# Rescheduling the tail of the gated recurrence: the last block's gate matmuls, the last gelu tile and the final output product

A Trainium2 kernel in raw Bass, reviewed for correctness before it was run.

## The reference

~~~python
import jax, jax.numpy as jnp
from jax import lax
import numpy as np
D_MODEL = 1024
BATCH = 1
SEQ = 1024
DEPTH = 2
N_META = 16
CONV_CH = 512
CONV_K = 31
ATT_HEADS = 8
HEAD_DIM = 64
ATT_WIDTH = ATT_HEADS * HEAD_DIM
IDX_HEADS = 8
IDX_DIM = 64
TOPK_MAX = 256
Q_BLOCK = 128
ROPE_THETA = 10000.0
AB_SPLIT_WIDTHS = (CONV_CH, CONV_CH, ATT_WIDTH, ATT_WIDTH, ATT_WIDTH, IDX_HEADS * IDX_DIM, IDX_DIM, IDX_HEADS)
RNN_WIDTH = 1280
RNN_BLOCKS = 10
RNN_BLOCK_W = RNN_WIDTH // RNN_BLOCKS
RNN_CONV_K = 4
RG_C = 8.0
N_GROUPS = 4
EXPERTS_PER_GROUP = 8
N_EXPERTS = N_GROUPS * EXPERTS_PER_GROUP
TOP_K_INNER = 2
D_EXPERT = 512
EXPERT_BLOCK = 128
LN_EPS = 1e-5
DN_ALPHA = (2 * DEPTH) ** 0.25
DN_BETA = (8 * DEPTH) ** -0.25
N_EVEN = (DEPTH + 1) // 2
N_ODD = DEPTH // 2
kernel_name = 'hybrid_conv_dsa_rglru_hmoe'
def layer_norm(x, g, b):
    xf = x.astype(jnp.float32)
    mu = jnp.mean(xf, axis=-1, keepdims=True)
    var = jnp.mean(jnp.square(xf - mu), axis=-1, keepdims=True)
    y = (xf - mu) * lax.rsqrt(var + LN_EPS) * g.astype(jnp.float32) + b.astype(jnp.float32)
    return y.astype(x.dtype)
def causal_depthwise_conv(x, w, b):
    width, ch = w.shape
    y = lax.conv_general_dilated(x, w[:, None, :].astype(x.dtype), window_strides=(1,),
                                 padding=[(width - 1, 0)], dimension_numbers=('NWC', 'WIO', 'NWC'),
                                 feature_group_count=ch)
    return y + b.astype(x.dtype)
def rope(t, pos):
    d = t.shape[-1]
    half = d // 2
    inv_freq = ROPE_THETA ** (-2.0 * jnp.arange(half, dtype=jnp.float32) / d)
    ang = pos.astype(jnp.float32)[:, None] * inv_freq[None, :]
    cos = jnp.cos(ang)[None, :, None, :]
    sin = jnp.sin(ang)[None, :, None, :]
    t1 = t[..., :half].astype(jnp.float32)
    t2 = t[..., half:].astype(jnp.float32)
    return jnp.concatenate([t1 * cos - t2 * sin, t1 * sin + t2 * cos], axis=-1).astype(t.dtype)
def sparse_index_attention(q, k, v, qi, ki, wi, topk):
    bsz, length = q.shape[:2]
    n_blocks = -(-length // Q_BLOCK)
    padded = n_blocks * Q_BLOCK
    def pad(t):
        return jnp.pad(t, [(0, 0), (0, padded - length)] + [(0, 0)] * (t.ndim - 2))
    q, k, v, qi, ki, wi = (pad(t) for t in (q, k, v, qi, ki, wi))
    key_pos = jnp.arange(padded)
    ki32 = ki.astype(jnp.float32)
    take = jax.vmap(lambda t, i: t[i])
    def to_blocks(t):
        return jnp.moveaxis(t.reshape((bsz, n_blocks, Q_BLOCK) + t.shape[2:]), 1, 0)
    def block(args):
        qb, qib, wib, qpos = args
        logits = jnp.einsum('bqhd,bsd->bqhs', qib.astype(jnp.float32), ki32) * (IDX_DIM ** -0.5)
        score = jnp.einsum('bqhs,bqh->bqs', jax.nn.relu(logits), wib.astype(jnp.float32))
        score = jnp.where((key_pos[None, :] <= qpos[:, None])[None], score, -jnp.inf)
        _, idx = lax.top_k(score, topk)
        valid = idx <= qpos[None, :, None]
        k_sel = take(k, idx)
        v_sel = take(v, idx)
        s = jnp.einsum('bqhd,bqkhd->bqhk', qb.astype(jnp.float32), k_sel.astype(jnp.float32)) * (HEAD_DIM ** -0.5)
        p = jax.nn.softmax(jnp.where(valid[:, :, None, :], s, -jnp.inf), axis=-1)
        return jnp.einsum('bqhk,bqkhd->bqhd', p, v_sel.astype(jnp.float32)).astype(qb.dtype)
    out = lax.map(block, (to_blocks(q), to_blocks(qi), to_blocks(wi), key_pos.reshape(n_blocks, Q_BLOCK)))
    return jnp.moveaxis(out, 0, 1).reshape(bsz, padded, ATT_HEADS, HEAD_DIM)[:, :length]
def conv_sparse_attn_mixer(h, pos, n_keys, w_in, conv_w, conv_b, ln_g, ln_b, w_out):
    bsz, length, _ = h.shape
    offsets = np.cumsum(AB_SPLIT_WIDTHS)[:-1].tolist()
    a_val, a_gate, q, k, v, qi, ki, wi = jnp.split(h @ w_in, offsets, axis=-1)
    a = a_val * jax.nn.sigmoid(a_gate)
    a = jax.nn.silu(layer_norm(causal_depthwise_conv(a, conv_w, conv_b), ln_g, ln_b))
    q = rope(q.reshape(bsz, length, ATT_HEADS, HEAD_DIM), pos)
    k = rope(k.reshape(bsz, length, ATT_HEADS, HEAD_DIM), pos)
    v = v.reshape(bsz, length, ATT_HEADS, HEAD_DIM)
    qi = rope(qi.reshape(bsz, length, IDX_HEADS, IDX_DIM), pos)
    ki = rope(ki[:, :, None, :], pos)[:, :, 0]
    wi = wi * (IDX_HEADS ** -0.5)
    topk = min(TOPK_MAX, n_keys // 4)
    o = sparse_index_attention(q, k, v, qi, ki, wi, topk).reshape(bsz, length, ATT_WIDTH)
    return jnp.concatenate([a, o], axis=-1) @ w_out
def rg_lru(xr, w_a, b_a, w_x, b_x, lam):
    bsz, length, width = xr.shape
    xb = xr.reshape(bsz, length, RNN_BLOCKS, RNN_BLOCK_W)
    r = jax.nn.sigmoid(jnp.einsum('blnc,ncd->blnd', xb, w_a).reshape(bsz, length, width) + b_a).astype(jnp.float32)
    i = jax.nn.sigmoid(jnp.einsum('blnc,ncd->blnd', xb, w_x).reshape(bsz, length, width) + b_x).astype(jnp.float32)
    log_a = -RG_C * r * jax.nn.softplus(-lam.astype(jnp.float32))
    a = jnp.exp(log_a)
    u = jnp.sqrt(-jnp.expm1(2.0 * log_a)) * (i * xr.astype(jnp.float32))
    def combine(left, right):
        a1, b1 = left
        a2, b2 = right
        return a1 * a2, a2 * b1 + b2
    _, hs = lax.associative_scan(combine, (a, u), axis=1)
    return hs.astype(xr.dtype)
def rglru_mixer(h, w_in, conv_w, conv_b, w_a, b_a, w_x, b_x, lam, w_out):
    gate, xr = jnp.split(h @ w_in, 2, axis=-1)
    xr = causal_depthwise_conv(xr, conv_w, conv_b)
    y = rg_lru(xr, w_a, b_a, w_x, b_x, lam)
    return (jax.nn.gelu(gate) * y) @ w_out
def grouped_expert_ffn(xf, eid, w_gate, w_up, w_down):
    n_tok, d = xf.shape
    n_pairs = eid.shape[0]
    n_exp = w_gate.shape[0]
    order = jnp.argsort(eid)
    e_sorted = eid[order]
    counts = jnp.bincount(eid, length=n_exp)
    padded = (counts + EXPERT_BLOCK - 1) // EXPERT_BLOCK * EXPERT_BLOCK
    start = jnp.cumsum(counts) - counts
    pend = jnp.cumsum(padded)
    pstart = pend - padded
    dest = (pstart[e_sorted] + jnp.arange(n_pairs) - start[e_sorted]).astype(jnp.int32)
    n_blocks = -(-(n_pairs + n_exp * (EXPERT_BLOCK - 1)) // EXPERT_BLOCK)
    cap = n_blocks * EXPERT_BLOCK
    tok = jnp.full((cap,), n_tok, jnp.int32).at[dest].set((order // TOP_K_INNER).astype(jnp.int32))
    block_expert = jnp.minimum(jnp.searchsorted(pend, jnp.arange(n_blocks) * EXPERT_BLOCK, side='right'), n_exp - 1)
    x_pad = jnp.concatenate([xf, jnp.zeros((1, d), xf.dtype)], axis=0)
    xb = x_pad[tok].reshape(n_blocks, EXPERT_BLOCK, d)
    def run(args):
        xblk, e = args
        return (jax.nn.silu(xblk @ w_gate[e]) * (xblk @ w_up[e])) @ w_down[e]
    yb = lax.map(run, (xb, block_expert)).reshape(cap, d)
    slot_of_pair = jnp.zeros((n_pairs,), jnp.int32).at[order].set(dest)
    return yb[slot_of_pair]
def hierarchical_moe(h, wg, bg, we, be, w_gate, w_up, w_down):
    bsz, length, d = h.shape
    n_tok = bsz * length
    xf = h.reshape(n_tok, d)
    g_prob = jax.nn.softmax((xf @ wg + bg).astype(jnp.float32), axis=-1)
    g_p, g_idx = lax.top_k(g_prob, 1)
    e_logits = (xf @ we + be).astype(jnp.float32).reshape(n_tok, N_GROUPS, EXPERTS_PER_GROUP)
    e_logits = jnp.take_along_axis(e_logits, g_idx[:, :, None], axis=1)[:, 0]
    e_top, e_idx = lax.top_k(e_logits, TOP_K_INNER)
    gate = g_p * jax.nn.softmax(e_top, axis=-1)
    expert = (g_idx * EXPERTS_PER_GROUP + e_idx).reshape(-1)
    y_pairs = grouped_expert_ffn(xf, expert, w_gate, w_up, w_down).reshape(n_tok, TOP_K_INNER, d)
    y = jnp.einsum('nkd,nk->nd', y_pairs, gate.astype(y_pairs.dtype))
    return y.reshape(bsz, length, d)
def setup_inputs(seed: int = 0) -> dict:
    key = jax.random.key(seed)
    it = iter(jax.random.split(key, 32))
    def nrm(shape, scale):
        return jax.random.normal(next(it), shape, jnp.float32) * scale
    in_ab = int(sum(AB_SPLIT_WIDTHS))
    a0 = jax.random.uniform(next(it), (N_ODD, RNN_WIDTH), jnp.float32, minval=0.9, maxval=0.999)
    s = a0 ** (1.0 / RG_C)
    lam = jnp.log(s) - jnp.log1p(-s)
    return {
        'x': nrm((BATCH, SEQ, D_MODEL), 1.0),
        'meta_tokens': nrm((N_META, D_MODEL), 1.0),
        'ab_w_in': nrm((N_EVEN, D_MODEL, in_ab), D_MODEL ** -0.5),
        'ab_conv_w': nrm((N_EVEN, CONV_K, CONV_CH), CONV_K ** -0.5),
        'ab_conv_b': nrm((N_EVEN, CONV_CH), 0.02),
        'ab_ln_g': 1.0 + nrm((N_EVEN, CONV_CH), 0.02),
        'ab_ln_b': nrm((N_EVEN, CONV_CH), 0.02),
        'ab_w_out': nrm((N_EVEN, CONV_CH + ATT_WIDTH, D_MODEL), (CONV_CH + ATT_WIDTH) ** -0.5 * DN_BETA),
        'c_w_in': nrm((N_ODD, D_MODEL, 2 * RNN_WIDTH), D_MODEL ** -0.5),
        'c_conv_w': nrm((N_ODD, RNN_CONV_K, RNN_WIDTH), RNN_CONV_K ** -0.5),
        'c_conv_b': nrm((N_ODD, RNN_WIDTH), 0.02),
        'c_gate_a_w': nrm((N_ODD, RNN_BLOCKS, RNN_BLOCK_W, RNN_BLOCK_W), RNN_BLOCK_W ** -0.5),
        'c_gate_a_b': nrm((N_ODD, RNN_WIDTH), 0.02),
        'c_gate_x_w': nrm((N_ODD, RNN_BLOCKS, RNN_BLOCK_W, RNN_BLOCK_W), RNN_BLOCK_W ** -0.5),
        'c_gate_x_b': nrm((N_ODD, RNN_WIDTH), 0.02),
        'c_lambda': lam,
        'c_w_out': nrm((N_ODD, RNN_WIDTH, D_MODEL), RNN_WIDTH ** -0.5 * DN_BETA),
        'moe_router_group_w': nrm((DEPTH, D_MODEL, N_GROUPS), D_MODEL ** -0.5),
        'moe_router_group_b': nrm((DEPTH, N_GROUPS), 0.01),
        'moe_router_expert_w': nrm((DEPTH, D_MODEL, N_EXPERTS), D_MODEL ** -0.5),
        'moe_router_expert_b': nrm((DEPTH, N_EXPERTS), 0.01),
        'moe_w_gate': nrm((DEPTH, N_EXPERTS, D_MODEL, D_EXPERT), D_MODEL ** -0.5),
        'moe_w_up': nrm((DEPTH, N_EXPERTS, D_MODEL, D_EXPERT), D_MODEL ** -0.5),
        'moe_w_down': nrm((DEPTH, N_EXPERTS, D_EXPERT, D_MODEL), D_EXPERT ** -0.5 * DN_BETA),
        'ln_mix_g': 1.0 + nrm((DEPTH, D_MODEL), 0.02),
        'ln_mix_b': nrm((DEPTH, D_MODEL), 0.02),
        'ln_ffn_g': 1.0 + nrm((DEPTH, D_MODEL), 0.02),
        'ln_ffn_b': nrm((DEPTH, D_MODEL), 0.02),
    }
def reference(x, meta_tokens, ab_w_in, ab_conv_w, ab_conv_b, ab_ln_g, ab_ln_b, ab_w_out,
              c_w_in, c_conv_w, c_conv_b, c_gate_a_w, c_gate_a_b, c_gate_x_w, c_gate_x_b, c_lambda, c_w_out,
              moe_router_group_w, moe_router_group_b, moe_router_expert_w, moe_router_expert_b,
              moe_w_gate, moe_w_up, moe_w_down, ln_mix_g, ln_mix_b, ln_ffn_g, ln_ffn_b):
    bsz, seq, d = x.shape
    meta = jnp.broadcast_to(meta_tokens[None].astype(x.dtype), (bsz, N_META, d))
    h = jnp.concatenate([meta, x], axis=1)
    pos = jnp.arange(N_META + seq)
    for layer in range(DEPTH):
        j = layer // 2
        if layer % 2 == 0:
            m = conv_sparse_attn_mixer(h, pos, seq, ab_w_in[j], ab_conv_w[j], ab_conv_b[j],
                                       ab_ln_g[j], ab_ln_b[j], ab_w_out[j])
        else:
            m = rglru_mixer(h, c_w_in[j], c_conv_w[j], c_conv_b[j], c_gate_a_w[j], c_gate_a_b[j],
                            c_gate_x_w[j], c_gate_x_b[j], c_lambda[j], c_w_out[j])
        h = layer_norm(DN_ALPHA * h + m, ln_mix_g[layer], ln_mix_b[layer])
        f = hierarchical_moe(h, moe_router_group_w[layer], moe_router_group_b[layer],
                             moe_router_expert_w[layer], moe_router_expert_b[layer],
                             moe_w_gate[layer], moe_w_up[layer], moe_w_down[layer])
        h = layer_norm(DN_ALPHA * h + f, ln_ffn_g[layer], ln_ffn_b[layer])
    return h[:, N_META:]
_drawn_inputs = setup_inputs
def setup_inputs(seed=0):
    import zlib
    import numpy as np
    out = dict(_drawn_inputs(seed))
    spreads = {}
    factors = {'ab_conv_b': 4.657,
     'ab_ln_g': 6.657,
     'ab_ln_b': 7.095,
     'c_gate_a_b': 33.95,
     'c_gate_x_b': 8.0,
     'moe_router_group_b': 6.628,
     'moe_router_expert_b': 7.085}
    for name, (base, spread) in spreads.items():
        noise = np.random.default_rng([zlib.crc32(name.encode()), seed]).standard_normal(out[name].shape)
        drawn = base * np.exp(spread * noise) if base else spread * noise
        out[name] = __import__('jax').numpy.asarray(drawn.astype(out[name].dtype))
    for name, factor in factors.items():
        out[name] = (out[name] * factor).astype(out[name].dtype)
    return out
~~~

## The kernel before

This version passed the check below.

Parts that the change does not touch are left out, as marked.

~~~python
from contextlib import ExitStack
import numpy as np
import concourse.bass as bass
from concourse import mybir
ALU = mybir.AluOpType
ACT = mybir.ActivationFunctionType
F32 = mybir.dt.float32
F32R = mybir.dt.float32r
BF16 = mybir.dt.bfloat16
I32 = mybir.dt.int32
U32 = mybir.dt.uint32
X = mybir.AxisListType.X
P = 128
D = 1024
KC = D // P
META = 16
SEQ = 1024
T = META + SEQ
TP = 1044
TC = TP // 3
NB = 1 + SEQ // P
CONV_CH, CONV_K = 512, 31
CT = CONV_CH // P
HEADS, HD = 8, 64
TOPK = 256
RNN = 1280
RT = RNN // P
RCONV = 4
NG, EPG, NE = 4, 8, 32
GP = 8
NL = GP + NE
FE = 512
MAXB = -(-(2 * T + NE * (P - 1)) // P)
ALPHA = float(4 ** 0.25)
EPS = 1e-5
NEG = -1.0e30
INDEX_PAIRS = 3
GLU_PAIRS = 4
EARLY_GATES = 2
PAIRS = INDEX_PAIRS + GLU_PAIRS + 4
ROT_PAIRS = PAIRS - GLU_PAIRS
ROT_QI, ROT_KI, ROT_Q, ROT_K = 0, 2, 3, 5
KEY_BITS = 32
RAW = 4
PAIR_TILES = 2 * (4 + GLU_PAIRS - EARLY_GATES)
ROUNDS_AT = [4] + 9 * [1, 2] + [1] + (2 * PAIR_TILES - 19) * [0]
PH = 4
NPH, TPH = T // PH, TP // PH
SHIFTS = -(-(CONV_K + PH - 1) // PH)
CG = CONV_CH * PH // P
GC = P // PH
C_ID, C_TRI, C_ONE, C_CAUSAL, C_I32 = 0, 128, 256, 384, 512
C_I128 = C_I32 + NE
C_IB = C_I128 + P
C_ROW = C_IB + MAXB
C_META = C_ROW + 1
C_PAIR = C_META + 1
C_LOW = C_PAIR + 4 * NB
C_PHASE = C_LOW + 4 * NB
C_ALL = C_PHASE + P
UNUSED = 4096
# ... lines 62 to 78 left out
class Ctx:
# ... lines 80 to 90 left out
    def sb(self, name, shape, dtype=F32, side=None):
        return self.stack.enter_context(self.nc.sbuf_tensor(name, shape, dtype, side=side))
    def ps(self, name, shape):
        return self.stack.enter_context(self.nc.psum_tensor(name, shape, F32))
    def sem(self, name):
        self.sems.append(self.nc.alloc_semaphore(name))
# ... lines 97 to 99 left out
STORE_INC = 4 * 16
RIGHT = "right"
def project_pairs(nc, name, hT_hi, hT_lo, w_d, pair0, loops, act_step, step, last_step, steps, store, extra,
                  weights, beside, beside_act, prefetch, behind_act, behind_pool):
    with Ctx(nc) as c:
# ... lines 105 to 142 left out
        def _(act):
            def split_hi(p, s):
                act.wait_ge(w_loaded[s], 16 * p + 16)
                act.wait_ge(mm_done[s], p)
                act.activation(w_hi[:, s, :], raw[:, s, :], ACT.Copy).then_inc(hi_done[s], 1)
            def take(kind, p, s):
                act.wait_ge(mm_done[s], p + 1)
                act.wait_ge(used, max(p, 1))
                act_step(act, kind, stages[:, p % 2, :, :], ps[s], s, p).then_inc(taken[s], 1)
            for s in range(2):
                act.sem_inc(taken[s], 1)
# ... lines 154 to 165 left out
        def lows_and_steps(eng):
# ... lines 167 to 170 left out
            def work(kind, p, steps0):
# ... lines 172 to 174 left out
                for s in range(2):
                    eng.wait_ge(taken[s], p + 2)
                if kind == 0:
                    eng.wait_ge(stored, p * STORE_INC + STORE_INC)
# ... lines 179 to 197 left out
        def _(dve):
            beside(dve)
            dve.wait_ge(taken[0], n_pairs + 1)
            dve.wait_ge(mm_done[1], n_pairs)
            last_step(dve, stages[:, (n_pairs - 1) % 2, 0, :], ps[1][:, :, 0:TC], n_pairs - 1).then_inc(finished, 1)
            dve.wait_ge(finished, 1)
        @block.tensor
        def _(pe):
            with pe.Fori(0, n_pairs) as p:
                for s in range(2):
                    pe.wait_ge(lo_done[s], p + 1)
                    pe.wait_ge(taken[s], p + 1)
                    for j in range(3):
                        for k in range(KC):
# ... lines 212 to 215 left out
def rotary_pairs(nc, name, hT_hi, hT_lo, w_pairs_d, pair0, loops, cs, rot_d, rot0, glu=None, **kw):
# ... lines 217 to 222 left out
    def act_step(act, kind, stage, ps, s, p):
        fn = ACT.Sigmoid if kind and s == 0 else ACT.Copy
        return act.activation(stage[:, s, :].rearrange("p (j n) -> p j n", j=3), ps[:, :, 0:TC], fn)
    def step(eng, ch, kind, stage, t, p, between=None):
        if kind:
            tile = glu[:, (p - loops[0][1]) * TP:(p - loops[0][1] + 1) * TP].rearrange("p (r n) -> p r n", r=PH)
# ... lines 229 to 242 left out
WIDTH = [tok0(b) + toks(b) for b in range(NB)]
AT = [sum(WIDTH[:b]) for b in range(NB + 1)]
PICKED = [b for b in range(NB) if WIDTH[b] > TOPK]
NPICK = len(PICKED)
# ... lines 247 to 250 left out
LEAD_TILES = 3
UNIT_HEADS = {0: 8, 1: 4, 2: 2, 3: 2}
BANK_HEADS = {0: 8, 1: 2}
SCORE_UNITS = [(b, h, UNIT_HEADS.get(b, 1)) for b in range(NB) for h in range(0, HEADS, UNIT_HEADS.get(b, 1))]
DENSE_UNITS = sum(n > 1 for _, _, n in SCORE_UNITS)
LAST_GATE_BLOCK = 7
def gates_behind(u):
    return 0 if u < 0 else min(u + 1 if u < DENSE_UNITS else DENSE_UNITS + (u - DENSE_UNITS) // 2 + 1, 3 * KC)
def index_and_gates(nc, hT_d, hT_hi, hT_lo, w_d, cs, cos_d, sin_d, small, const, logits, rot_d, stage, score, qi, glu, weights, relu_out):
    ORDER_P = (2, 0, 1)
    TILES = [(p, s) for p in ORDER_P for s in range(2)] + [(PAIRS - EARLY_GATES + p, s) for p in range(EARLY_GATES) for s in range(2)]
    TILES += [(INDEX_PAIRS, s) for s in range(2)]
    NI, NT = 2 * INDEX_PAIRS, len(TILES)
    CUT = [min(w, 1024) for w in WIDTH]
    TAIL = WIDTH[-1] - 1024
    h_raw = score[:, 0:RAW * TP].rearrange("p (s n) -> p s n", s=RAW)
    u, ro = (score[:, a * TP:(a + 2) * TP].rearrange("p (s n) -> p s n", s=2) for a in (0, 2))
    with Ctx(nc) as c:
# ... lines 269 to 290 left out
        def _(sp):
            def load_w(n):
                p, s = TILES[n]
                if n >= 2:
                    sp.wait_ge(w_lo_done, min(n - 1, NI))
                if n >= NI + 2:
                    sp.wait_ge(gate_lo_done, n - 1 - NI)
# ... lines 298 to 341 left out
            load_w(11)
            sp.wait_ge(small_loaded, 16 * len(small))
        @block.scalar
        def _(act):
            def w_high(n):
                act.wait_ge(w_loaded[n % 2], 16 * (n // 2 + 1))
                if n >= 2:
                    act.wait_ge(tile_mm, min(n - 1, NI))
                if n >= NI + 2:
                    act.wait_ge(gate_mm, 3 * (n - 1 - NI))
                act.activation(w_hi[:, n % 2, :], raw[:, n % 2, :], ACT.Copy).then_inc(w_hi_done, 1)
            def h_high(k):
                act.wait_ge(h_loaded[k % RAW], 16 * (k // RAW + 1))
                act.activation(hT_hi[:, k, :], h_raw[:, k % RAW, :], ACT.Copy).then_inc(h_hi_done, 1)
            def take(n):
                act.wait_ge(tile_mm, n + 1)
                if n >= 2:
                    act.wait_ge(turned, n // 2)
                    act.wait_ge(wi_mm, 1)
                act.activation(stage[:, n % 2, :].rearrange("p (j n) -> p j n", j=3), tile_ps[n % 2][:, :, 0:TC], ACT.Copy
                               ).then_inc(taken, 1)
            def take_gate(g, j):
                act.wait_ge(gate_mm, bank_of(g, j))
# ... lines 365 to 419 left out
        def _(dve):
# ... lines 421 to 428 left out
            def rotate(i):
                cos, sin = cs[:, 0, :], cs[:, 1, :]
                dve.wait_ge(taken, 2 * i + 2)
                if i:
                    dve.wait_ge(stored, STORE_INC * i)
# ... lines 434 to 515 left out
        def _(pe):
            def product(n, out, k, j):
                a, m = slice(k * P, (k + 1) * P), slice(j * TC, (j + 1) * TC)
                return mm3(pe, out, (w_hi[:, n % 2, a], w_lo[:, n % 2, a]), (hT_hi[:, k, m], hT_lo[:, k, m]), k == 0, k == KC - 1)
            def gate_steps(ms):
                for m in ms:
                    g, j, k = m // (3 * KC), m // KC % 3, m % KC
                    if m % (3 * KC) == 0:
                        pe.wait_ge(gate_lo_done, g + 1)
                    if k == 0:
                        if g:
                            pe.wait_ge(gate_taken, bank_of(g - 1, j))
                        else:
                            pe.wait_ge(taken, NI - 1)
                    last = product(NI + g, bank[:, j, 0:TC], k, j)
                    if k == KC - 1:
# ... lines 532 to 544 left out
            for k in range(KC):
                pe.wait_ge(h_lo_done, k + 1)
                for n in range(2):
# ... lines 548 to 551 left out
                    if k == KC - 1:
                        last.then_inc(tile_mm, 1)
            for n in range(2, NI):
                pe.wait_ge(w_lo_done, n + 1)
                pe.wait_ge(taken, n - 1)
                for j in range(3):
                    for k in range(KC):
                        last = product(n, tile_ps[n % 2][:, j, 0:TC], k, j)
                last.then_inc(tile_mm, 1)
                if n == 2:
                    pe.wait_ge(small_loaded, 16 * len(small))
                    for b in range(NB):
                        last = pe.transpose(side_ps[0:toks(b), META * b:META * (b + 1)], stage[0:META, 0, tok0(b):tok0(b) + toks(b)],
                                            const[0:META, C_ID:C_ID + META])
                    last.then_inc(wi_mm, 1)
            LEAD = LEAD_TILES * 3 * KC
# ... lines 568 to 571 left out
            pe.wait_ge(wi_done, 1)
            pe.wait_ge(taken, NI)
            for h in range(HEADS):
                o, q, a = side_ps[:, h * TAIL:(h + 1) * TAIL], qi[:, h, tok0(NB - 1):T], slice(CUT[-1], WIDTH[-1])
# ... lines 576 to 581 left out
ON_ACT = (5, 7, 8)
class Keys:
    STEPS = 3
    BEFORE = 2
# ... lines 586 to 590 left out
    def search(self, dve, step, counted, act_counted, score, junk):
# ... lines 592 to 600 left out
        for i in range(KEY_BITS):
# ... lines 602 to 605 left out
            for k, (n, b) in enumerate(ours):
# ... lines 607 to 611 left out
                elif k == 0:
                    dve.tensor_scalar(bit, bit, 1, None, ALU.logical_shift_right)
            dve.wait_ge(counted, (i + 1) * len(ours))
            dve.wait_ge(act_counted, (i + 1) * len(ON_ACT))
            ch.link(dve.tensor_tensor(keep, cnt(0, NPICK), self.most[:, 0:NPICK], ALU.is_le))
            ch.link(dve.copy_predicated(thr, keep, cand))
# ... lines 618 to 638 left out
VB = 7
VALUES_AFTER = {3: (0, 1), 4: (2, 3), 5: (4, 5, 6), 6: (7, 8)}
OUTER = 4
def project_v(nc, const, hT_hi, hT_lo, raw, loaded, first_chunk, v, score, keys, glu, glu_d, load_first):
    W = HEADS * HD
    with Ctx(nc) as c:
# ... lines 645 to 700 left out
        def _(act):
            def take(b):
                act.wait_ge(mm_done, b + 1)
                if b == 0:
# ... lines 705 to 768 left out
ORDER = (0, 8, 1, 7, 2, 6, 3, 5, 4)
STEPS = [(h, b) for h in range(HEADS) for b in ORDER]
N = len(STEPS)
PAIR_END = 2 * NB
GROUP = 4
def key_groups(b):
    return [range(j, min(j + GROUP, b + 1)) for j in range(0, b + 1, GROUP)]
AHEAD, EARLY_GROUPS, DEN_AFTER = 3, 2, 2
# ... lines 777 to 791 left out
UNITS = [[n] if n % NB == 0 else [n, n + 1] for n in range(N) if n % NB == 0 or n % NB % 2 == 1]
UNIT_OF = {n: u for u, ns in enumerate(UNITS) for n in ns}
PAIR_UNITS = len(UNITS) // (HEADS // 2)
BANDS, BAND_RING = SHIFTS * 3, 2
FIRST_TAPS, TAPS_A, TAPS_B = 2 * BANDS, 5, 4
TAPS = CG * BANDS
CONV_STEPS = -(-(TAPS - FIRST_TAPS) // (TAPS_A + TAPS_B))
W4 = CG // CT
BESIDE_PART = {0: 0, 1: 1, 3: 2}
MEAN_STEPS = 4
MEAN_AT, CENTRE_AT, VAR_AT, ROOT_AT, SCALE_AT, SWISH_AT, OUT_AT = (CONV_STEPS + n for n in (1, 6, 8, 13, 15, 17, 18))
# ... lines 803 to 812 left out
def attention_and_conv(nc, first, band_loaded, loaded, const, v, score, oT, glu4, cb, lnp, a_d, aT):
    at, norm_at = group_order()
    turned_before = [sum(len(key_groups(b)) for _, b in STEPS[:n]) for n in range(N + 1)]
    PAD = SHIFTS - 1
    with Ctx(nc) as d:
# ... lines 818 to 927 left out
        def _(pe):
# ... lines 929 to 982 left out
            def values(n):
                h, b = STEPS[n]
                q, u = toks(b), UNIT_OF[n]
                pe.wait_ge(t_free, at[n] + len(key_groups(b)))
                if u >= 2:
                    pe.wait_ge(o_done, u - 1)
# ... lines 989 to 1026 left out
        def _(act):
# ... lines 1028 to 1065 left out
            def exps(n):
# ... lines 1067 to 1069 left out
                if n >= 2:
                    act.wait_ge(t_mm, at[n - 2] + len(key_groups(STEPS[n - 2][1])))
                act.activation(pr[0:q, n % 2, 0:w], sm[0:q, n % 2, 0:w], ACT.Exp, bias=nmx[0:q, n % 2:n % 2 + 1],
                               scale=-1.0, accum_out=den[0:q, b, h:h + 1]).then_inc(exp_done, 1)
# ... lines 1074 to 1115 left out
        def _(dve):
            def biased(n):
# ... lines 1118 to 1122 left out
                dve.tensor_tensor_reduce(sm[0:q, n % 2, 0:w], s_ps[0:q, 0:w], score[0:q, AT[b]:AT[b] + w], -HD ** -0.5,
                                         3.0e38, ALU.add, ALU.min, nmx[0:q, n % 2:n % 2 + 1]).then_inc(s_read, 1)
            def p_low(n, early):
                q = toks(STEPS[n][1])
# ... lines 1127 to 1210 left out
LN_STEPS = 7
HALVES = (slice(0, 512), slice(512, 1024))
def layer_norm_rows(dve, ch, x, add_rows, between, stat, gb, q, out, out_free, var_done, root_done, normed, n):
    for j, a in enumerate(HALVES):
        if j:
# ... lines 1216 to 1287 left out
LATE = 2
def mix_out(nc, name, const, srcs, w_d, resid_d, gb_d, wr_d, rb_d, h_d, sum_d, logits, picks, first, scratch=None):
    K = sum(n for _, n, _ in srcs)
# ... lines 1291 to 1294 left out
    TURN_AT = 11
# ... lines 1296 to 1303 left out
    with Ctx(nc) as c:
# ... lines 1305 to 1324 left out
        N = len(blocks)
# ... lines 1326 to 1340 left out
        def _(pool):
# ... lines 1342 to 1345 left out
            for s in range(2):
                pool.wait_ge(stored[s], 32 * len(blocks[s::2]))
        @block.scalar
        def _(act):
# ... lines 1350 to 1373 left out
        def _(dve):
# ... lines 1375 to 1396 left out
            for n, b in enumerate(blocks):
                q = toks(b)
                res = res2[n % 2]
                ch = Chain(dve, chain, n * LN_STEPS)
                def between():
                    if n >= 2:
                        dve.wait_ge(rank_mm, n - 1)
# ... lines 1404 to 1481 left out
EXPERT_CHUNK, EXPERT_CHUNKS = 2048, 6
BEFORE_CHANGE, BEHIND_CHANGE = slice(0, 2), slice(2, None)
SUM_CHUNKS, GAIN_CHUNK = (2, 3, 4, 5, 0), 1
# ... lines 1485 to 1502 left out
def experts(nc, name, const, picks, h_d, sum_d, wg_d, wu_d, wd_d, first, raw, sums):
    CH, NCH = EXPERT_CHUNK, EXPERT_CHUNKS
    nb = NB - first
    B = slice(first, NB)
    n_tok = T if first == 0 else SEQ
    with Ctx(nc) as c:
# ... lines 1509 to 1530 left out
        N_AT, E_AT, R_AT = 0, 1, 1 + MAXB
# ... lines 1532 to 1544 left out
        WG, WU, WD = (0, 1), (2, 3), (4, 5)
        FIRST_LOADS = (0, 1, 2)
# ... lines 1547 to 1840 left out
        def _(pe):
# ... lines 1842 to 1858 left out
            def up(i, g):
                ps = (g_ps, u_ps)[i // 2]
                pe.wait_ge(lo_done[i], g + 1)
                for k in range(4 * (i % 2), 4 * (i % 2) + 4):
                    a = slice((k % 4) * FE, (k % 4 + 1) * FE)
                    last = mm3(pe, ps[:], (x_hi[:, k, :], x_lo[:, k, :]), (w_hi[:, i, a], w_lo[:, i, a]),
                               k == 0, k == KC - 1)
                last.then_inc(used[i], 1)
            def first_gate():
                def cols(k):
                    return k // 4, slice((k % 4) * FE, (k % 4 + 1) * FE)
                pe.wait_ge(x_half_hi, 1)
                for k in range(KC):
# ... lines 1872 to 1884 left out
            def down(g, beside=None):
                pe.wait_ge(h_lo_done, g + 1)
                if not (isinstance(g, int) and g == 0):
                    pe.wait_ge(y_taken, g)
                for i in WD:
                    pe.wait_ge(lo_done[i], g + 1)
                    for k in (2 * i - 8, 2 * i - 7):
                        for j in range(2):
                            a = slice((k % 2) * D + j * 512, (k % 2) * D + j * 512 + 512)
                            last = mm3(pe, y_ps[:, j, :], (h_hi[:, k, :], h_lo[:, k, :]), (w_hi[:, i, a], w_lo[:, i, a]),
                                       k == 0, k == 3)
                    last.then_inc(used[i], 1)
                    if i == WD[0] and beside is not None:
                        beside()
            def last_down(m):
                pe.wait_ge(h_lo_done, m + 2)
                for k in range(FE // P):
# ... lines 1902 to 1904 left out
                    for j, ps in enumerate((g_ps, u_ps)):
                        a = slice((k % 2) * D + j * 512, (k % 2) * D + j * 512 + 512)
                        last = mm3(pe, ps[:], (x_hi[:, k, :], x_lo[:, k, :]), (w_hi[:, i, a], w_lo[:, i, a]), k == 0, k == 3)
                last.then_inc(y_mm, 1)
# ... lines 1909 to 1928 left out
            for j in range(2):
                pe.wait_ge(hot_b, j + 1)
                for b in range(first, NB - LATE):
                    slots(j, b, j == 0 and b == first, False)
            pe.wait_ge(placed, 1)
            for j in range(2):
                pe.wait_ge(hot_b, j + 3)
                for b in range(NB - LATE, NB):
                    last = slots(j, b, False, j == 1 and b == NB - 1)
            last.then_inc(slots_mm, 1)
            pe.wait_ge(blk_done, 1)
# ... lines 1940 to 1946 left out
            for j in range(2):
                pe.wait_ge(hot_g, j + 1)
                pe.wait_ge(wide_done, j + 1)
                for b in range(first, NB):
                    last = pe.matmul(y_ps[:, 0, 0:MAXB], is_pf[:, j, b, :], is_g[:, j, b, :], start=j == 0 and b == first,
                                     stop=j == 1 and b == NB - 1)
            last.then_inc(by_slot_mm, 1)
            up_turn(0)
# ... lines 1955 to 1963 left out
TURN_SETS = 2
TILE_STEPS = 3 * KC
BLOCKS_OF = [sum(tok0(b) < (j + 1) * TC for b in range(NB)) for j in range(3)]
STEPS_BEHIND = {5: 4, 6: 4, 7: 4, 8: TILE_STEPS - 12}
class OddTiles:
    def __init__(self, c, raw):
# ... lines 1970 to 1973 left out
        self.w_loaded = [c.sem(f"odd_w_loaded{s}") for s in range(2)]
        self.hi_done, self.lo_done, self.tile_mm = (c.sem("odd_" + n) for n in ("hi", "lo", "mm"))
    def split_hi(self, act, n):
        act.wait_ge(self.w_loaded[n % 2], 16 * (n // 2 + 1))
        if n >= 2:
            act.wait_ge(self.tile_mm, n - 1)
        act.activation(self.w_hi[:, n % 2, :], self.raw[:, n % 2, :], ACT.Copy).then_inc(self.hi_done, 1)
    def split_lo(self, eng, n):
# ... lines 1982 to 1984 left out
    def step(self, pe, n, i, hT_hi, hT_lo):
        j, k = divmod(i, KC)
        w, m = slice(k * P, (k + 1) * P), slice(j * TC, (j + 1) * TC)
        return mm3(pe, self.ps[n % 2][:, j, 0:TC], (self.w_hi[:, n % 2, w], self.w_lo[:, n % 2, w]),
                   (hT_hi[:, k, m], hT_lo[:, k, m]), k == 0, k == KC - 1)
def combine(nc, name, const, sums, out_d, hT_hi, hT_lo, beside=None, odd=None):
    blocks, x = sums.blocks, sums.rows
    N = len(blocks)
    turned = hT_hi is not None
    with Ctx(nc) as c:
# ... lines 1995 to 2008 left out
        def _(sp):
# ... lines 2010 to 2012 left out
            for n, b in enumerate(blocks):
                at = tok0(b) - sums.out0
                if n < N - 1 or turned:
                    sp.wait_ge(normed, n + 1)
                else:
# ... lines 2018 to 2021 left out
        def _(dve):
# ... lines 2023 to 2034 left out
            def gain(n):
                dve.wait_ge(centred, n + 1)
                g = g_ps[0:toks(blocks[n]), :, :].rearrange("p a n -> p (a n)")
                dve.tensor_tensor(x(n), x(n), g, ALU.mult).then_inc(gained, 1)
                if n == N - 1 and not turned:
                    dve.wait_ge(gained, N)
                    dve.wait_ge(bias_in, 1)
# ... lines 2042 to 2048 left out
            for n in range(N + 4):
# ... lines 2050 to 2055 left out
                if 2 <= n <= N + 1:
                    gain(n - 2)
                if turned and n >= 4:
                    low(n - 4)
            if turned:
# ... lines 2061 to 2063 left out
        def _(act):
            def root(n):
                act.wait_ge(var_done, n + 1)
                act.activation(col(n, 15), col(n, 14), ACT.Sqrt).then_inc(root_done, 1)
# ... lines 2068 to 2077 left out
            for n in range(N + 3):
                if n < N:
                    root(n)
                if 1 <= n <= N:
                    centre(n - 1)
                if turned and n in (5, N):
                    odd.split_hi(act, n // N)
                if turned and n >= 3:
                    high(n - 3)
        @block.gpsimd
        def _(pool):
            pool.wait_ge(sums.gains_loaded, 32)
            n_here = N if turned else N - 1
            for n in range(n_here):
                pool.wait_ge(gained, n + 1)
                pool.tensor_tensor(x(n), x(n), sums.gain(1)[0:toks(blocks[n]), :], ALU.add).then_inc(normed, 1)
                if turned and n in (4, N - 1):
                    odd.split_lo(pool, n // (N - 1))
            pool.wait_ge(normed, n_here)
            if turned:
                pool.wait_ge(odd.lo_done, 2)
        if turned:
            @block.tensor
            def _(pe):
                for n in range(N):
                    q = toks(blocks[n])
                    pe.wait_ge(normed, n + 1)
                    if n >= TURN_SETS:
                        pe.wait_ge(lo_d, n - TURN_SETS + 1)
                    for k in range(KC):
                        last = pe.transpose(t_ps[n % TURN_SETS][:, k // 4, (k % 4) * P:(k % 4) * P + q], x(n)[:, k * P:(k + 1) * P],
                                            const[0:q, C_ID:C_ID + q])
                    last.then_inc(t_mm, 1)
                    for i in range(sum(STEPS_BEHIND.get(m, 0) for m in range(n)), sum(STEPS_BEHIND.get(m, 0) for m in range(n + 1))):
                        if i == 0:
                            pe.wait_ge(odd.lo_done, 1)
                        if i % KC == 0:
                            pe.wait_ge(lo_d, BLOCKS_OF[i // KC])
                        if i == 2 * KC:
                            pe.wait_ge(padded, 2)
                        last = odd.step(pe, 0, i, hT_hi, hT_lo)
                last.then_inc(odd.tile_mm, 1)
ODD_TILES = [(0, 1)] + [tile for t in range(RT) for tile in ((t + 1, 1), (t, 0)) if tile[0] < RT]
GATE_UNITS = [(j, a0, min(TC, T - a0)) for j in range(2) for a0 in range(0, T, TC)]
GATE_EVERY, FIRST_GATE = 2, 12
def gated_recurrence(nc, const, hT_hi, hT_lo, w_pairs_d, odd, wab, wab_loaded, rp, gate):
    B_A, B_X, LAM, CB, CW = 0, RT, 2 * RT, 3 * RT, 4 * RT
    NT, NU = len(ODD_TILES), len(GATE_UNITS)
    with Ctx(nc) as c:
        xr = c.sb("xr", [P, 2, RCONV - 1 + TP])
        xc, a, tt, rr, ii = (c.sb("rg_" + n, [P, 2, T]) for n in ("xc", "a", "t", "r", "i"))
        sp_, sp8 = c.sb("rg_sp", [P, 3 * RT]), const[:, C_PHASE:C_PHASE + 3 * RT]
        ps, lo_done, tile_mm, taken = odd.ps, odd.lo_done, odd.tile_mm, c.sem("odd_taken")
        g_ps = [odd.bank[:, 6 + s, :] for s in range(2)]
        lam_d, neg_d, zero_d, chain = (c.sem("rg_" + n) for n in ("lam", "neg", "z", "ch"))
        conv_d, gate_mm, sig_d, act_d, e_d, sq_d, ix_d, h_d, y_d = (
            c.sem("rg_" + n) for n in ("cd", "mm", "sg", "ad", "ed", "sq", "ix", "h", "y"))
        block = c.block()
        @block.sync
        def _(sp):
            for n, (t, s) in enumerate(ODD_TILES):
                if n >= 2:
                    sp.wait_ge(lo_done, n - 1)
                    sp.dma_start(odd.raw[:, n % 2, :], w_pairs_d[t, :, s, :]).then_inc(odd.w_loaded[n % 2], 16)
        @block.tensor
        def _(pe):
            def project(n):
                t = 0 if n == 1 else n // 2 if n % 2 else None
                pe.wait_ge(lo_done, n + 1)
                if n >= 2:
                    pe.wait_ge(taken, n - 1)
                for j in range(3):
                    for k in range(KC):
                        last = odd.step(pe, n, j * KC + k, hT_hi, hT_lo)
                        i, between = divmod(j * KC + k + 1 - (FIRST_GATE if t == 0 else 0), 1 if n == NT - 1 else GATE_EVERY)
                        if t is not None and between == 0 and 1 <= i <= NU:
                            gate_unit(t, i - 1)
                last.then_inc(tile_mm, 1)
            def gate_unit(t, i):
                j, a0, n = GATE_UNITS[i]
                if t == 0 and i == 0:
                    pe.wait_ge(wab_loaded, 16)
                if i == 0:
                    pe.wait_ge(conv_d, t + 1)
                u = t * NU + i
                if u >= 2:
                    pe.wait_ge(sig_d, u - 1)
                pe.matmul(g_ps[u % 2][:, 0:n], wab[:, j * RT + t, :], xc[:, t % 2, a0:a0 + n], start=True, stop=True
                          ).then_inc(gate_mm, 1)
            for n in range(1, NT):
                project(n)
        @block.scalar
        def _(act):
            def split_hi(n):
                odd.split_hi(act, n)
            def take(n):
                t, s = ODD_TILES[n]
                act.wait_ge(tile_mm, n + 1)
                src = ps[n % 2][:, :, 0:TC]
                if s:
                    if t >= 2:
                        act.wait_ge(conv_d, t - 1)
                    act.activation(xr[:, t % 2, RCONV - 1:].rearrange("p (j n) -> p j n", j=3), src, ACT.Copy).then_inc(taken, 1)
                else:
                    act.activation(gate[:, t, :].rearrange("p (j n) -> p j n", j=3), src, ACT.Gelu_apprx_tanh).then_inc(taken, 1)
            def sigmoids(t):
                if t >= 2:
                    act.wait_ge(h_d, t - 1)
                for i, (j, a0, n) in enumerate(GATE_UNITS):
                    u = t * NU + i
                    act.wait_ge(gate_mm, u + 1)
                    dst, col = ((rr, B_A), (ii, B_X))[j]
                    act.activation(dst[:, t % 2, a0:a0 + n], g_ps[u % 2][:, 0:n], ACT.Sigmoid, bias=rp[:, col + t:col + t + 1]
                                   ).then_inc(sig_d, 1)
            def decays(t):
                s = t % 2
                act.wait_ge(sig_d, NU * (t + 1))
                if t >= 2:
                    act.wait_ge(y_d, t - 1)
                act.activation(tt[:, s, :], rr[:, s, :], ACT.Tanh, scale=sp8[:, t:t + 1]).then_inc(act_d, 1)
                act.activation(a[:, s, :], rr[:, s, :], ACT.Exp, scale=sp8[:, RT + t:RT + t + 1]).then_inc(act_d, 1)
                act.wait_ge(act_d, 3 * t + 2)
                act.activation(rr[:, s, :], rr[:, s, :], ACT.Exp, scale=sp8[:, 2 * RT + t:2 * RT + t + 1]).then_inc(act_d, 1)
            def root(t):
                act.wait_ge(e_d, t + 1)
                act.activation(tt[:, t % 2, :], tt[:, t % 2, :], ACT.Sqrt).then_inc(sq_d, 1)
            take(0)
            lam = rp[:, LAM:LAM + RT]
            act.activation(sp_[:, 0:RT], lam, ACT.Abs).then_inc(lam_d, 1)
            act.activation(sp_[:, 2 * RT:3 * RT], lam, ACT.Relu, scale=-1.0).then_inc(lam_d, 1)
            act.wait_ge(lam_d, 1)
            act.activation(sp_[:, RT:2 * RT], sp_[:, 0:RT], ACT.Exp, scale=-1.0).then_inc(lam_d, 1)
            act.wait_ge(lam_d, 3)
            act.activation(sp_[:, 0:RT], sp_[:, RT:2 * RT], ACT.Ln, bias=1.0).then_inc(lam_d, 1)
            split_hi(2)
            act.wait_ge(neg_d, 3)
            for t in range(RT):
                if t:
                    take(2 * t)
                    if t + 1 < RT:
                        split_hi(2 * t + 2)
                sigmoids(t)
                if t + 1 < RT:
                    take(2 * t + 1)
                    split_hi(2 * t + 3)
                decays(t)
                root(t)
            take(NT - 1)
        @block.vector
        def _(dve):
            ch = Chain(dve, chain)
            def split_lo(n):
                odd.split_lo(dve, n)
            def conv(t):
                s = t % 2
                tile = 0 if t == 0 else 2 * t - 1
                dve.wait_ge(taken, tile + 1)
                if t >= 2:
                    dve.wait_ge(ix_d, t - 1)
                    dve.wait_ge(gate_mm, NU * (t - 1))
                for j in range(RCONV):
                    src, wj = xr[:, s, j:j + T], rp[:, CW + RT * j + t:CW + RT * j + t + 1]
                    if j == 0:
                        ins = dve.tensor_scalar(xc[:, s, :], src, wj, rp[:, CB + t:CB + t + 1], ALU.mult, ALU.add)
                    else:
                        ins = dve.scalar_tensor_tensor(xc[:, s, :], src, wj, xc[:, s, :], ALU.mult, ALU.add)
                    if j < RCONV - 1:
                        ch.link(ins)
                ins.then_inc(conv_d, 1)
            def scan(t):
                s = t % 2
                dve.wait_ge(ix_d, t + 1)
                dve.wait_ge(sq_d, t + 1)
                ch.link(dve.tensor_tensor(ii[:, s, :], ii[:, s, :], tt[:, s, :], ALU.mult))
                dve.tensor_tensor_scan(tt[:, s, :], a[:, s, :], ii[:, s, :], 0.0, ALU.mult, ALU.add).then_inc(h_d, 1)
            dve.memset(xr[:, :, 0:RCONV - 1], 0.0).then_inc(zero_d, 1)
            dve.wait_ge(zero_d, 1)
            conv(0)
            dve.wait_ge(lam_d, 4)
            ch.link(dve.tensor_tensor(sp_[:, RT:2 * RT], sp_[:, 0:RT], sp_[:, 2 * RT:3 * RT], ALU.add))
            for n, by in enumerate((8.0, -8.0, -16.0)):
                dve.tensor_scalar(sp8[:, n * RT:(n + 1) * RT], sp_[:, RT:2 * RT], by, None, ALU.mult).then_inc(neg_d, 1)
            split_lo(2)
            for t in range(RT):
                if t + 1 < RT:
                    split_lo(2 * t + 3)
                    conv(t + 1)
                dve.wait_ge(act_d, 3 * t + 3)
                dve.scalar_tensor_tensor(tt[:, t % 2, :], rr[:, t % 2, :], 1.0, tt[:, t % 2, :], ALU.add, ALU.mult).then_inc(e_d, 1)
                scan(t)
                if t + 2 < RT:
                    split_lo(2 * t + 4)
        @block.gpsimd
        def _(pool):
            def gated(t):
                pool.wait_ge(sig_d, NU * (t + 1))
                pool.wait_ge(conv_d, t + 1)
                pool.tensor_tensor(ii[:, t % 2, :], ii[:, t % 2, :], xc[:, t % 2, :], ALU.mult).then_inc(ix_d, 1)
            def out(t):
                pool.wait_ge(h_d, t + 1)
                pool.wait_ge(taken, min(2 * t + 3, NT))
                pool.tensor_tensor(gate[:, t, 0:T], tt[:, t % 2, :], gate[:, t, 0:T], ALU.mult).then_inc(y_d, 1)
            gated(0)
            for t in range(RT):
                if t + 1 < RT:
                    gated(t + 1)
                out(t)
            pool.wait_ge(y_d, RT)
def trunk(nc, A, out):
    dram = lambda n, s, d=F32: nc.dram_tensor(n, s, d).ap()
    rot_d = dram("rot", (ROT_PAIRS, 4, 2, 32, TP))
    h1_d, h2_d, h3_d = dram("h1", (T, D)), dram("h2", (T, D)), dram("h3", (SEQ, D))
    s1_d, s3_d = dram("sum1", (T, D)), dram("sum3", (SEQ, D))
    glu_d, a_d = dram("glu_rows", (CONV_CH, PH, TPH)), dram("conv_rows", (CONV_CH, PH, NPH))
    with Ctx(nc) as g:
        const = g.sb("const", [P, C_ALL])
        cb, lnp, rp = g.sb("conv_b", [P, CG]), g.sb("lnp", [P, 2 * CG]), g.sb("rp", [P, 8 * RT])
        logits = g.sb("logits", [P, NB, NL])
        wv_loaded = [g.sem(f"wv_loaded{k}") for k in range(KC)]
        band_loaded, qk_loaded = [g.sem(f"band_loaded{i}") for i in range(BAND_RING)], g.sem("qk_loaded")
        with Ctx(nc) as c:
            glu = c.sb("glu", [P, CG * TPH])
            score, keys = c.sb("score", [P, AT[-1]]), Keys(c)
            glu4 = glu[:].rearrange("p (g n) -> p g n", g=CG)
            aT = glu[:, 0:CT * T].rearrange("p (t x) -> p t x", t=CT)
            with Ctx(nc) as x:
                pre = x.sb("pre", [P, BAND_RING * SHIFTS * P + 2 * TP], side=RIGHT)
                wv_raw = pre[:, 0:KC * HEADS * HD].rearrange("p (k n) -> p k n", k=KC)
                first = first_loads(pre, rot_d, A["conv_band"], band_loaded, qk_loaded)
                def load_first(sp):
                    _, _, load_head, load_band = first
                    load_band(sp, 0)
                    load_head(sp, 0)
                    load_band(sp, 1)
                with Ctx(nc) as d:
# ... lines 2313 to 2354 left out
        with Ctx(nc) as c:
            with Ctx(nc) as d:
                with Ctx(nc) as e:
# ... lines 2358 to 2360 left out
                    hT_hi, hT_lo = d.sb("h2T_hi", [P, KC, TP], F32R, side=RIGHT), d.sb("h2T_lo", [P, KC, TP], F32R, side=RIGHT)
                    odd_raw, wab = d.sb("odd_w_raw", [P, 2, KC * P], side=RIGHT), d.sb("rg_w", [P, 2 * RT, P], side=RIGHT)
                    odd, wab_loaded = OddTiles(d, odd_raw), d.sem("rg_wl")
                    def load_odd(sp):
                        for n, (t, s) in enumerate(ODD_TILES[:2]):
                            sp.dma_start(odd_raw[:, n, :], A["w_odd"][t, :, s, :]).then_inc(odd.w_loaded[n], 16)
                        sp.dma_start(wab[:], A["w_rg"]).then_inc(wab_loaded, 16)
                    combine(nc, "c0", const, sums, h2_d, hT_hi, hT_lo, beside=load_odd, odd=odd)
                gate = c.sb("gate", [P, RT, TP])
                gated_recurrence(nc, const, hT_hi, hT_lo, A["w_odd"], odd, wab, wab_loaded, rp, gate)
            mix_out(nc, "m1", const, [(gate, RT, False)], A["w_out1"], h2_d, A["ln_mix1"], A["wr1"], A["rb1"],
                    h3_d, s3_d, logits, picks, 1)
        with Ctx(nc) as c:
# ... lines 2374 to 2377 left out
def lay_out(i):
# ... lines 2379 to 2390 left out
    ki_wi = [np.tile(ki[:, 32 * half:32 * half + 32], (1, 4)) for half in range(2)]
# ... lines 2392 to 2396 left out
    w_odd = np.stack([np.stack([tile(cin[:, t * P:(t + 1) * P]), tile(cin[:, RNN + t * P:RNN + (t + 1) * P])], axis=1)
                      for t in range(RT)])
    pos = np.arange(TP, dtype=np.float32)
    inv = (np.float32(10000.0) ** (np.float32(-2.0) * np.arange(32, dtype=np.float32) / np.float32(64))).astype(np.float32)
# ... lines 2401 to 2420 left out
    by_group = lambda m: np.tile(m.reshape(CG, GC).T, (PH, 1))
# ... lines 2422 to 2428 left out
    A = {
        "hT": hT.reshape(KC, P, TP), "h0": h0, "w_even": w_even, "cos": np.tile(np.cos(ang), (4, 1)), "sin": np.tile(np.sin(ang), (4, 1)),
# ... lines 2431 to 2445 left out
def kernel(**inputs):
# ... lines 2447 to 2450 left out
    aps = {k: nc.dram_tensor("in_" + k, v.shape, mybir.dt.from_np(v.dtype), kind="ExternalInput").ap() for k, v in arrays.items()}
    out = nc.dram_tensor("out", (SEQ, D), F32, kind="ExternalOutput").ap()
# ... lines 2453 to 2456 left out
~~~

## The change

The last gate-branch tile no longer shares the tensor engine with the last recurrence block's gate matmuls. Those matmuls move one tile earlier, behind the second half of tile 18, so sigmoids, decays and the final scan can start sooner. Tile 19 is then handed over in thirds: each finished PSUM bank goes through gelu on the scalar engine and is multiplied by the scan output on the vector engine. The aim is a shorter serial tail before `mix_out`, with unchanged arithmetic.

~~~diff
--- before.py
+++ after.py
@@ -2118,17 +2118,24 @@
                         last = odd.step(pe, 0, i, hT_hi, hT_lo)
                 last.then_inc(odd.tile_mm, 1)
 ODD_TILES = [(0, 1)] + [tile for t in range(RT) for tile in ((t + 1, 1), (t, 0)) if tile[0] < RT]
 GATE_UNITS = [(j, a0, min(TC, T - a0)) for j in range(2) for a0 in range(0, T, TC)]
-GATE_EVERY, FIRST_GATE = 2, 12
+GATE_EVERY, FIRST_GATE, LAST_GATE = 2, 12, 12
+def gate_steps(n):
+    if n == len(ODD_TILES) - 2:
+        return RT - 1, LAST_GATE
+    if n == len(ODD_TILES) - 1 or n > 1 and n % 2 == 0:
+        return None, 0
+    return n // 2, FIRST_GATE if n == 1 else 0
 def gated_recurrence(nc, const, hT_hi, hT_lo, w_pairs_d, odd, wab, wab_loaded, rp, gate):
     B_A, B_X, LAM, CB, CW = 0, RT, 2 * RT, 3 * RT, 4 * RT
     NT, NU = len(ODD_TILES), len(GATE_UNITS)
     with Ctx(nc) as c:
         xr = c.sb("xr", [P, 2, RCONV - 1 + TP])
         xc, a, tt, rr, ii = (c.sb("rg_" + n, [P, 2, T]) for n in ("xc", "a", "t", "r", "i"))
         sp_, sp8 = c.sb("rg_sp", [P, 3 * RT]), const[:, C_PHASE:C_PHASE + 3 * RT]
         ps, lo_done, tile_mm, taken = odd.ps, odd.lo_done, odd.tile_mm, c.sem("odd_taken")
+        last_third, third_taken, last_out = c.sem("odd_third"), c.sem("odd_third_taken"), c.sem("rg_last_out")
         g_ps = [odd.bank[:, 6 + s, :] for s in range(2)]
         lam_d, neg_d, zero_d, chain = (c.sem("rg_" + n) for n in ("lam", "neg", "z", "ch"))
         conv_d, gate_mm, sig_d, act_d, e_d, sq_d, ix_d, h_d, y_d = (
             c.sem("rg_" + n) for n in ("cd", "mm", "sg", "ad", "ed", "sq", "ix", "h", "y"))
@@ -2141,19 +2148,22 @@
                     sp.dma_start(odd.raw[:, n % 2, :], w_pairs_d[t, :, s, :]).then_inc(odd.w_loaded[n % 2], 16)
         @block.tensor
         def _(pe):
             def project(n):
-                t = 0 if n == 1 else n // 2 if n % 2 else None
+                t, first = gate_steps(n)
                 pe.wait_ge(lo_done, n + 1)
                 if n >= 2:
                     pe.wait_ge(taken, n - 1)
                 for j in range(3):
                     for k in range(KC):
                         last = odd.step(pe, n, j * KC + k, hT_hi, hT_lo)
-                        i, between = divmod(j * KC + k + 1 - (FIRST_GATE if t == 0 else 0), 1 if n == NT - 1 else GATE_EVERY)
+                        i, between = divmod(j * KC + k + 1 - first, GATE_EVERY)
                         if t is not None and between == 0 and 1 <= i <= NU:
                             gate_unit(t, i - 1)
-                last.then_inc(tile_mm, 1)
+                    if n == NT - 1:
+                        last.then_inc(last_third, 1)
+                if n < NT - 1:
+                    last.then_inc(tile_mm, 1)
             def gate_unit(t, i):
                 j, a0, n = GATE_UNITS[i]
                 if t == 0 and i == 0:
                     pe.wait_ge(wab_loaded, 16)
@@ -2210,20 +2220,24 @@
             act.wait_ge(lam_d, 3)
             act.activation(sp_[:, 0:RT], sp_[:, RT:2 * RT], ACT.Ln, bias=1.0).then_inc(lam_d, 1)
             split_hi(2)
             act.wait_ge(neg_d, 3)
-            for t in range(RT):
+            for t in range(RT - 1):
                 if t:
                     take(2 * t)
-                    if t + 1 < RT:
-                        split_hi(2 * t + 2)
+                    split_hi(2 * t + 2)
                 sigmoids(t)
-                if t + 1 < RT:
-                    take(2 * t + 1)
-                    split_hi(2 * t + 3)
+                take(2 * t + 1)
+                split_hi(2 * t + 3)
                 decays(t)
                 root(t)
-            take(NT - 1)
+            sigmoids(RT - 1)
+            decays(RT - 1)
+            root(RT - 1)
+            take(NT - 2)
+            for j in range(3):
+                act.wait_ge(last_third, j + 1)
+                act.activation(gate[:, RT - 1, j * TC:(j + 1) * TC], ps[(NT - 1) % 2][:, j, 0:TC], ACT.Gelu_apprx_tanh).then_inc(third_taken, 1)
         @block.vector
         def _(dve):
             ch = Chain(dve, chain)
             def split_lo(n):
@@ -2266,24 +2280,31 @@
                 dve.scalar_tensor_tensor(tt[:, t % 2, :], rr[:, t % 2, :], 1.0, tt[:, t % 2, :], ALU.add, ALU.mult).then_inc(e_d, 1)
                 scan(t)
                 if t + 2 < RT:
                     split_lo(2 * t + 4)
+            dve.wait_ge(h_d, RT)
+            for j in range(3):
+                m = slice(j * TC, min((j + 1) * TC, T))
+                dve.wait_ge(third_taken, j + 1)
+                dve.tensor_tensor(gate[:, RT - 1, m], tt[:, (RT - 1) % 2, m], gate[:, RT - 1, m], ALU.mult).then_inc(last_out, 1)
+            dve.wait_ge(last_out, 3)
         @block.gpsimd
         def _(pool):
             def gated(t):
                 pool.wait_ge(sig_d, NU * (t + 1))
                 pool.wait_ge(conv_d, t + 1)
                 pool.tensor_tensor(ii[:, t % 2, :], ii[:, t % 2, :], xc[:, t % 2, :], ALU.mult).then_inc(ix_d, 1)
             def out(t):
                 pool.wait_ge(h_d, t + 1)
-                pool.wait_ge(taken, min(2 * t + 3, NT))
+                pool.wait_ge(taken, 2 * t + 3)
                 pool.tensor_tensor(gate[:, t, 0:T], tt[:, t % 2, :], gate[:, t, 0:T], ALU.mult).then_inc(y_d, 1)
             gated(0)
             for t in range(RT):
                 if t + 1 < RT:
                     gated(t + 1)
-                out(t)
-            pool.wait_ge(y_d, RT)
+                if t < RT - 1:
+                    out(t)
+            pool.wait_ge(y_d, RT - 1)
 def trunk(nc, A, out):
     dram = lambda n, s, d=F32: nc.dram_tensor(n, s, d).ap()
     rot_d = dram("rot", (ROT_PAIRS, 4, 2, 32, TP))
     h1_d, h2_d, h3_d = dram("h1", (T, D)), dram("h2", (T, D)), dram("h3", (SEQ, D))
~~~

## The check

The check is the build for the chip, then a run in the instruction-level simulator with its race detector on. The run must end, and the outputs must be finite and agree with the reference within bounds. The ways it can end:

A. it passes
B. a data race: two accesses to the same memory (SBUF, PSUM or DRAM) that nothing orders, a PSUM bank conflict among them
C. a semaphore race: a wait that different increments can meet, or an increment or clear that is not ordered with a wait and can change what the wait sees
D. deadlock or hang: instructions wait on each other for ever, whether the build finds the cycle, the simulator stops, or the run times out
E. NaN or inf turns up in an output or on the way
F. wrong values: finite, but they differ from the reference by more than the check allows
G. a read of memory that was never written or still holds another tile's data, or an access out of bounds
H. the build refuses the kernel: no space, an operand or instruction that the hardware rules do not allow, or a check of the builder such as low-precision accumulation
I. the chip stops the program with an error

## The review, before the run

Constants: RT = 10, NT = 20, NU = 6, KC = 8, TC = 348, T = 1040, TP = 1044. So tile 17 is (9,1), tile 18 is (8,0) and tile 19 is (9,0).

**Gate placement.** `gate_steps` gives n=1 → (0,12), odd n=3..17 → (n//2,0), n=18 → (9,12) and n=19 → none. Each block 0..9 appears exactly once. With `first` = 12, the units fire where j*8+k+1 is 14, 16, …, 24, which is all six. The sixth is emitted after tile 18's last product and before `last.then_inc(tile_mm, 1)`. That increment still attaches to the product in `last`, the same shape n=1 already used.

**Deadlock, the riskiest part.**
- PE stops inside tile 18 on `pe.wait_ge(conv_d, t + 1)` = 10. conv(9) needs `taken` ≥ 18, `ix_d` ≥ 8 and `gate_mm` ≥ 48.
- take(17) needs `tile_mm` ≥ 18, which tile 17 supplies. DVE reaches conv(9) after split_lo(19), which depends on split_hi(19); that waits for `tile_mm` ≥ 18. Nothing here needs tile 18 to finish.
- ACT then runs decays(8) and root(8), with e_d = 9 coming after conv(9). sigmoids(9) alternates with PE through `sig_d` and `gate_mm`.
- Pool runs gated(9) before out(8), so out(8)'s wait for `taken` ≥ 19 cannot hold back ix_d = 10.
- take(18) follows root(9). Tile 19 needs only `taken` ≥ 18 and `lo_done` ≥ 20, so PE can proceed. No cycle remains.

**Semaphore totals.**
- `tile_mm` ends at 19: one from `combine` plus tiles 1..18. take(18) waits for 19, and nothing waits for 20.
- `taken` ends at 19, and out(8) waits for 2·8+3 = 19.
- `y_d` ends at 9 and Pool waits for `RT - 1`.
- `last_third`, `third_taken` and `last_out` each reach 3, have one incrementing engine, and are waited to 3 before the block ends.
- The other final values (`sig_d` 60, `act_d` 30, `h_d` 10, `ix_d` 10) are still waited on.

**PSUM.** Tile 19 uses `ps[1]`, last read by take(17), and `taken` ≥ 18 covers that. ACT reads third j after `last_third` ≥ j+1 while PE writes the next third. The `[:, j, 0:TC]` indexing and `odd.bank[:, 6 + s, :]` for the gates point to one bank per third, though the `ps` definition is not shown. The Trainium skill's "PSUM — Partial Sum Buffer" page makes concurrent access safe in different banks, and says matmuls complete in issue order, so each third's increment covers all its products. Gate banks still wait `sig_d` ≥ u-1.

**SBUF reuse.**
- xc slot 1: conv(9) waits for gated(7) and block 7's gate matmuls.
- rr and ii slot 1: sigmoids(9) waits `h_d` ≥ 8.
- tt and a slot 1: `y_d` ≥ 8 covers scan(7) and out(7).
- tt slot 0, read by the late out(8), has no later writer.
- w_hi slot 1: split_hi(19) waits for tile 17's matmuls.

**Final product.** DVE reads its own scan result after `dve.wait_ge(h_d, RT)`. The skill's "VectorE: DVE Perf Modes" page says program order alone is not enough for such a read. The slices are 0:348, 348:696 and 696:1040, each after its own `third_taken`. Pool no longer touches `gate[:, 9]`. ACT writes all 1044 columns as before, so padding is unchanged.

**Shapes, names, numerics.** Source and destination of each third are [128, 348]. The module-level `gate_steps` does not collide with the nested function of that name in `index_and_gates`. Function, factors and dtypes are unchanged; only Pool becomes DVE for one fp32 product.

**Block exit.** PE's last work is observed by ACT, ACT's by DVE, and DVE and Pool wait on their own final writes. Memory handed to `mix_out` is quiet.

The least trusted place is the PE stop inside tile 18 on conv(9), together with take(18) now coming after root(9). The chain above closes it.

A 94%, B 2%, C 1%, D 1%, E 0.3%, F 0.7%, G 0.3%, H 0.5%, I 0.2%.

Forecast: A

## The result

The version passed the check.

## An earlier try

An earlier version of this change deadlocked:

~~~text
DeadlockException: Deadlock detected!
simulate(): machine quiescent with 12 timeline(s) still parked — deadlock:
  core 0 I-12574: parked on SemWait { wait: SyncWait { sync_type: semaphore, id: 120, ant_name: Some("rg_mm"), wait_mode: sem_ge_imm, wait_value: Some(55), wait_reg: None }, receive_overhead_ns: 8 }
  core 0 I-12576: parked on DeviceAcquire { device: Engine { engine: Activation, component: WAIT_STAGE }, role: OTHER, parts: DeviceParts { mask: 65535, mode: 0 } }
  core 0 I-12578: parked on DeviceAcquire { device: Engine { engine: Activation, component: WAIT_STAGE }, role: OTHER, parts: DeviceParts { mask: 65535, mode: 0 } }
  core 0 I-12580: parked on DeviceAcquire { device: Engine { engine: Activation, component: WAIT_STAGE }, role: OTHER, parts: DeviceParts { mask: 65535, mode: 0 } }
  core 0 I-12582: parked on DeviceAcquire { device: Engine { engine: Activation, component: WAIT_STAGE }, role: OTHER, parts: DeviceParts { mask: 65535, mode: 0 } }
  core 0 I-12584: parked on DeviceAcquire { device: Engine { engine: Activation, component: WAIT_STAGE }, role: OTHER, parts: DeviceParts { mask: 65535, mode: 0 } }
[cut]
~~~

From that version to this one:

~~~diff
--- before.py
+++ after.py
@@ -2113,19 +2113,19 @@
                             pe.wait_ge(odd.lo_done, 1)
                         if i % KC == 0:
                             pe.wait_ge(lo_d, BLOCKS_OF[i // KC])
                         if i == 2 * KC:
                             pe.wait_ge(padded, 2)
                         last = odd.step(pe, 0, i, hT_hi, hT_lo)
                 last.then_inc(odd.tile_mm, 1)
 ODD_TILES = [(0, 1)] + [tile for t in range(RT) for tile in ((t + 1, 1), (t, 0)) if tile[0] < RT]
 GATE_UNITS = [(j, a0, min(TC, T - a0)) for j in range(2) for a0 in range(0, T, TC)]
-GATE_EVERY, FIRST_GATE, LAST_GATE = 2, 12, 42
+GATE_EVERY, FIRST_GATE, LAST_GATE = 2, 12, 12
 def gate_steps(n):
     if n == len(ODD_TILES) - 2:
         return RT - 1, LAST_GATE
     if n == len(ODD_TILES) - 1 or n > 1 and n % 2 == 0:
         return None, 0
     return n // 2, FIRST_GATE if n == 1 else 0
 def gated_recurrence(nc, const, hT_hi, hT_lo, w_pairs_d, odd, wab, wab_loaded, rp, gate):
     B_A, B_X, LAM, CB, CW = 0, RT, 2 * RT, 3 * RT, 4 * RT
     NT, NU = len(ODD_TILES), len(GATE_UNITS)
~~~

## Which parts matter

Each of these was run through the same check:

- the change without its part at lines 2270 to 2270 (from `@block.gpsimd`) of the kernel before: gave wrong values ("output 0 (1, 1024, 1024): relative error 1.525e-01 (under 2e-2 is asked for); farthest at (0, 810, 81): 0.6671046614646912 for -0.6270379424095154")
- the change without its part at lines 2278 to 2285 (from `pool.wait_ge(taken, min(2 * t + 3, NT))`) of the kernel before: deadlocked ("DeadlockException: Deadlock detected! / simulate(): machine quiescent with 6 timeline(s) still parked — deadlock: /   core 0 I-12895: parked on SemWait { wait: SyncWait { sync_type: semaphore, id: 111, ant_name: Some("odd_taken"), wait_mode: sem_ge_imm, wait_value: Some(20), wait_reg: None }, receive_overhead_ns: 35 }")

## Why

The change holds because each hand-over it moves is counted again at its new place. The six gate matmuls of block 9 all still issue, tile 19 has its own three semaphores, and the last product is made exactly once.

**Gate matmuls.** `project` runs 3·KC = 24 steps per tile. With `first` = 12 and `GATE_EVERY` = 2, `divmod(j * KC + k + 1 - first, GATE_EVERY)` yields units 1 to 6 at steps 14, 16, …, 24. The sixth lands on the last step, so 12 is the largest start that fits.

The earlier try had `LAST_GATE` = 42. There the argument runs from -41 to -18, so `1 <= i <= NU` is never true and block 9 gets no gate matmul. `gate_mm` stops at 9·6 = 54, while `sigmoids(9)` opens with u = 54 and waits for 55. The report shows that wait: `rg_mm`, `Some(55)`. This is a wait with no increment left in the program, not a cycle. By the code, PE passes tiles 18 and 19 without issuing any unit of block 9. ACT is the waiter, and nothing later in any engine's order can release it. A start of 13 would lose only the sixth unit and leave ACT waiting for 60 (not run).

**Order on ACT.** PE now stops inside tile 18 for block 9: first on `conv_d` ≥ 10, then from the third unit (u = 56) on `sig_d` ≥ 55. In ACT's order `sigmoids(RT - 1)` stands before `take(NT - 2)`, so ACT supplies those sigmoids before it needs tile 18. With the old order, `take(18)` first, ACT would wait for `tile_mm` ≥ 19 ahead of `sigmoids(9)`, while PE inside tile 18 waited for a sigmoid that follows (not run). `conv(9)` needs `taken` ≥ 18, `ix_d` ≥ 8 and `gate_mm` ≥ 48, none of which needs tile 18.

**Pool.** Tile 19 no longer increments `taken`, which ends at 19 (tiles 0 to 18). With the old Pool lines, `out(9)` waits for min(21, 20) = 20. That run deadlocked on `odd_taken`, `Some(20)`, a second wait without a producer. For t ≤ 8, `2 * t + 3` equals the old expression, so it is the guard `if t < RT - 1` that removes this wait. `pool.wait_ge(y_d, RT - 1)` must follow, because only nine products increment `y_d`. Keeping RT there would hang Pool (not run).

**The last product.** Pool no longer multiplies block 9, so the three DVE products must. Without them `gate[:, 9]` stays a bare gelu, and the run gave a relative error of 1.525e-01. The operands are ordered by `dve.wait_ge(h_d, RT)` for the scan and `dve.wait_ge(third_taken, j + 1)` for each gelu. The slices 0:348, 348:696 and 696:1040 cover T once.

**Tile 19's banks.** PE starts on `ps[1]` after `taken` ≥ 18, which includes `take(17)`. ACT reads third j only after `last_third` ≥ j+1. The clean race check agrees with these orders.

**Not settled.** The run without the DVE products also lacked the end waits on `h_d` and `last_out`, and it was reported for wrong values. It does not show whether the wait on `last_out` is needed at block exit. No run removes a single wait, and no timing is shown.

## On a chip

ACT reads one third of tile 19 while PE writes the next; the Trainium skill's "PSUM — Partial Sum Buffer" page says this is clean on different banks and a hardware error on the same bank and quadrant, so on a chip it rests on each third having its own bank, as the `[:, j, 0:TC]` indexing suggests. Whether the shorter tail saves time on a chip is shown by nothing here.

## The review in hindsight

The forecast of A was right. The deciding step was the count under "Gate placement": "the units fire where j*8+k+1 is 14, 16, …, 24, which is all six", with each block 0 to 9 appearing exactly once. That same count, done with 42, gives no units and predicts the earlier deadlock at 55.

The totals also matched the runs. "`taken` ends at 19, and out(8) waits for 2·8+3 = 19" explains the hang at 20 when the old Pool lines stay. "Pool no longer touches `gate[:, 9]`" explains why the DVE products cannot be left out.

The review named PE's stop on `conv(9)`, together with the later `take(18)`, as the least trusted place. Its chain there is correct, and the order does matter. The two deadlocks that were run came from a different kind of fault: waits whose increments had vanished. The review closed both with its counts, but did not remark that 12 is the last start value that fits into 24 steps. That omission does not affect the conclusion.

## What to carry to other kernels

When work is placed inside another loop by a step offset, count how many of its units fall within the loop's trips: an offset past the end drops the increments silently, and the first wait on them hangs. When a hand-over moves to a new semaphore, recompute the final value of the old one and compare it with every remaining wait, on every engine. When the final write of a buffer moves between engines, check that exactly one engine still performs it; dropping it here ran to the end with finite, wrong values.
